# A change to a kernel

A Trainium2 kernel in Tile. Each change is traced through the code before it is run; then its result is given, and at the end why.

## The inputs

From the reference program:

~~~python
D_MODEL = 2048
BATCH = 1
SEQ = 256
DEPTH = 1
DEC_BATCH = 8
DEC_SEQ = 8
PAST_LEN = 2048
PAGE_SIZE = 128
N_META = 16
EPS = 1e-6
SSD_INNER = D_MODEL
SSD_HEADDIM = 64
SSD_HEADS = SSD_INNER // SSD_HEADDIM
SSD_GROUPS = 4
SSD_STATE = 128
SSD_CONV = 4
SSD_CHUNK = 128
SSD_CONV_DIM = SSD_INNER + 2 * SSD_GROUPS * SSD_STATE
POOL_WIDTH = D_MODEL
POOL_WINDOWS = (2, 4, 8, 16)
POOL_GROUPS = 4
POOL_GROUP_WIDTH = POOL_WIDTH // POOL_GROUPS
POOL_MAX = 16
N_BRANCH = 2
OFF_Z_SSD = 0
OFF_XBC = OFF_Z_SSD + SSD_INNER
OFF_DT = OFF_XBC + SSD_CONV_DIM
OFF_Z_POOL = OFF_DT + SSD_HEADS
OFF_U_POOL = OFF_Z_POOL + POOL_WIDTH
OFF_GATES = OFF_U_POOL + POOL_WIDTH
D_IN_PROJ = OFF_GATES + N_BRANCH * D_MODEL
kernel_name = "hybrid_ssd_pool_gated_decode_step"
_first_inputs = setup_inputs
_narrow_inputs = setup_inputs
~~~

The reference program's inputs, by name, type and shape:

~~~text
x_prompt: float32 [1, 256, 2048]
x_sample: float32 [8, 8, 2048]
state_conv: float32 [1, 8, 3, 3072]
state_ssm: float32 [1, 8, 32, 64, 128]
state_pool: float32 [1, 8, 15, 2048]
meta_tokens: float32 [16, 2048]
norm_w: float32 [1, 2048]
w_in: float32 [1, 2048, 13344]
conv_w: float32 [1, 4, 3072]
conv_b: float32 [1, 3072]
dt_bias: float32 [1, 32]
a_log: float32 [1, 32]
d_skip: float32 [1, 32]
ssd_norm_w: float32 [1, 2048]
w_proj_ssd: float32 [1, 2048, 2048]
pool_mix_w: float32 [1, 4, 512, 512]
pool_mix_b: float32 [1, 4, 512]
pool_scale: float32 [1, 2048]
w_proj_pool: float32 [1, 2048, 2048]
w_out: float32 [1, 2048, 2048]
final_norm_w: float32 [2048]
~~~

## The kernel

This version passes the check below. Parts that the changes do not touch are left out, as marked.

~~~python
from contextlib import ExitStack
import concourse.bass as bass
import concourse.tile as tile
from concourse import mybir
F32 = mybir.dt.float32
F32R = mybir.dt.float32r
AF = mybir.ActivationFunctionType
ALU = mybir.AluOpType
PSUM = bass.MemoryType.PSUM
DRAM = bass.MemoryType.DRAM
D = 2048
NMETA, SEQ, NSEQ, DEC = 16, 256, 8, 8
NP_, NS = NMETA + SEQ, NSEQ * DEC
T = NP_ + NS
TV = SEQ + NS
KT = 16
G, HPG, HD, NST = 4, 8, 64, 128
NH = G * HPG
EPS = 1e-6
RAWW = 3 + NP_ + NSEQ * (3 + DEC)
ACCW = RAWW - 3
UW = NP_ + NSEQ * (15 + DEC)
HW = 1024
TOK = ((0, 128), (128, 128), (256, 80))
CBC = ((0, 16, 272), (256, 128, 272), (400, 256, 336))
# ... lines 26 to 32 stand in the diff
STK = 40
SR = 3 * STK
T2 = NP_ - NMETA
_PC = {}
_o = 0
for _n, _w in (("norm_w", 16), ("conv_w", 96), ("conv_b", 24), ("d_skip", 16), ("ssd_norm_w", 16),
               ("pool_mix_b", 16), ("pool_scale", 16), ("final_w", 16), ("dt_bias", 32), ("a_log", 32)):
    _PC[_n] = (_o, _w)
    _o += _w
NPAR = _o
def _units():
# ... lines 44 to 46 left out
    for m in range(16):
        u.append(("br", m))
        if m + 4 < 16:
            u.append(("gs", m + 4))
    us = lambda g: [("u", 4 * g + i) for i in range(4)]
    zs = lambda g: [("zp", 4 * g + i) for i in range(4)]
    u += us(0) + us(1) + zs(0) + [("mix", 0)] + us(2) + zs(1) + [("mix", 1)] + us(3) + zs(2) + [("mix", 2)]
# ... lines 54 to 57 left out
def hybrid_step(tc, ctx, io):
    nc = tc.nc
    V, S, PE, GP, SY = nc.vector, nc.scalar, nc.tensor, nc.gpsimd, nc.sync
    cp = ctx.enter_context(tc.tile_pool(name="const", bufs=1))
    wp = ctx.enter_context(tc.tile_pool(name="wp", bufs=4))
    sp = ctx.enter_context(tc.tile_pool(name="slots", bufs=1))
    tp = ctx.enter_context(tc.tile_pool(name="tp", bufs=2))
    ps = ctx.enter_context(tc.tile_pool(name="ps", bufs=2, space=PSUM))
# ... lines 66 to 69 left out
    def slot(name, shape, dt=F32):
        tag = free_slots.pop(0)
        t = pool_of(tag).tile(shape, dt, tag=tag, name=name)
        live[name] = tag
        return t
# ... lines 75 to 77 left out
    def drop(*names):
        for n in names:
            free_slots.append(live.pop(n))
    scope = ExitStack()
    cv = scope.enter_context(tc.tile_pool(name="cv", bufs=2))
    par = cp.tile([128, NPAR], F32, name="par")
    ident = cp.tile([128, 128], F32, name="ident")
    ones = cp.tile([128, 128], F32, name="ones")
    cmask = cp.tile([128, CBW], F32, name="cmask")
    umask = cp.tile([SR, 13], F32, name="umask")
    ddU = cp.tile([SR, 2, NH], F32, name="ddU")
    sconv = cv.tile([128, 24, 24], F32, name="sconv", bufs=1)
    dtt = cp.tile([128, 3, NH], F32, name="dtt")
# ... lines 91 to 96 stand in the diff
    sched = {}
    now = [0]
    def at(q, f):
        assert q >= now[0]
        sched.setdefault(q, []).append(f)
    def later(d, f):
        at(now[0] + d, f)
    def tick(q):
        now[0] = q
        for f in sched.pop(q, ()):
            f()
        now[0] = q + 1
    raws = {}
    def load_w(i, h):
        t = wp.tile([128, HW], F32, tag="raw", name=f"raw{i}_{h}")
        SY.dma_start(out=t, in_=io["wall"][i, h])
        raws[i, h] = t
    whl = {}
    def prep_hi(i, h):
        r = raws[i, h]
        hi = wp.tile([128, HW], F32R, tag="hi", name=f"hi{i}_{h}")
        S.activation(hi, r, AF.Copy)
        whl[i, h] = hi
    def prep_lo(i, h):
        r, hi = raws.pop((i, h)), whl[i, h]
        lo = wp.tile([128, HW], F32R, tag="lo", name=f"lo{i}_{h}")
        V.tensor_tensor(out=lo, in0=r, in1=hi.bitcast(F32), op=ALU.subtract)
        whl[i, h] = (hi, lo)
# ... lines 125 to 145 stand in the diff
            load_w(*halves[nload[0]])
            nload[0] += 1
# ... lines 148 to 174 stand in the diff
        PE.matmul(acc[:, :n], lhsT=hi[:, c], rhs=bh, start=first, stop=False)
# ... lines 176 to 230 stand in the diff
            PE.transpose(pt[:n, 128 * i:128 * i + 128], draw[:, t0:t0 + n], ident)
        V.memset(drawT, 0.0)
# ... lines 233 to 266 stand in the diff
        def first():
            S.activation(a[:, a0:], r[:, a0:ACCW], AF.Identity, bias=pc("conv_b", c), scale=pc("conv_w", 4 * c))
        def taps():
            for k in range(1, 4):
                V.scalar_tensor_tensor(out=a[:, a0:], in0=r[:, a0 + k:k + ACCW], scalar=pc("conv_w", 4 * c + k), in1=a[:, a0:],
                                       op0=ALU.mult, op1=ALU.add)
# ... lines 273 to 284 stand in the diff
    def dt_chain():
        pm = slot("pm", [128, 3, T])
        sm = slot("sm", [128, 3, T])
        GP.dma_start(out=pm, in_=io["pmask"])
        GP.dma_start(out=sm, in_=io["smask"])
        wk = slot("dtw", [128, 4, T])
        dT = wk[0:32, 0, :]
        dd, ddT = wk[:, 1, 0:32], wk[0:32, 1, 32:112]
        ddR = wk[0:32, 2, 0:2 * SR]
        wk2 = wk[:, 2:4, :].rearrange("p a b -> p (a b)").rearrange("p (n c h) -> p n c h", c=3, h=NH)
        x, e, z, z2, q, dA, ea = (wk2[:, n] for n in range(7))
        ea = ea[:, 0, :]
        o, w = _PC["dt_bias"]
        bias = par[:, o:o + w]
        V.tensor_tensor(out=x, in0=drawT, in1=bias.unsqueeze(1).to_broadcast([128, 3, NH]), op=ALU.add)
        V.scalar_tensor_tensor(out=e, in0=x, scalar=-1.0, in1=x, op0=ALU.mult, op1=ALU.max)
        S.activation(e, e, AF.Exp, scale=-1.0)
        V.tensor_scalar(out=z, in0=e, scalar1=2.0, scalar2=None, op0=ALU.add)
        V.reciprocal(out=z, in_=z)
        V.tensor_tensor(out=z, in0=z, in1=e, op=ALU.mult)
        V.tensor_tensor(out=z2, in0=z, in1=z, op=ALU.mult)
        V.tensor_scalar(out=q, in0=z2, scalar1=2.0 / 15, scalar2=2.0 / 13, op0=ALU.mult, op1=ALU.add)
        for k in (11, 9, 7, 5, 3, 1):
            V.tensor_tensor(out=q, in0=q, in1=z2, op=ALU.mult)
            V.tensor_scalar(out=q, in0=q, scalar1=2.0 / k, scalar2=None, op0=ALU.add)
        V.tensor_tensor(out=q, in0=q, in1=z, op=ALU.mult)
        V.scalar_tensor_tensor(out=dtt, in0=x, scalar=0.0, in1=q, op0=ALU.max, op1=ALU.add)
        o, w = _PC["a_log"]
        S.activation(ea, par[:, o:o + w], AF.Exp)
        for i in range(3):
            V.scalar_tensor_tensor(out=dA[:, i, :], in0=dtt[:, i, :], scalar=-1.0, in1=ea, op0=ALU.mult, op1=ALU.mult)
        def pe():
            pt2 = ps.tile([128, 512], F32, tag="tr", name="ps_cum", bufs=NTR)
            pq = ps.tile([128, 512], F32, tag="tr", name="ps_cumT", bufs=NTR)
            for j, (mk, need) in enumerate(((pm, ((0, 1), (1,), (1, 2))), (sm, ((0, 1, 2), (1, 2), (2,))))):
                for i, (t0, n) in enumerate(TOK):
                    for s in need[i]:
                        sn = TOK[s][1]
                        PE.matmul(pt2[:n, 96 * j + 32 * i:96 * j + 32 * i + 32], lhsT=mk[:sn, s, t0:t0 + n],
                                  rhs=dA[:sn, s, :], start=(s == need[i][0]), stop=(s == need[i][-1]))
            for s, (s0, sn) in enumerate(TOK):
                PE.matmul(pq[:32, :T], lhsT=dA[:sn, s, :], rhs=pm[:sn, s, :], start=(s == 0), stop=(s == 2))
# ... lines 327 to 335 left out
            p = ps.tile([128, 512], F32, tag="tr", name="ps_dd", bufs=NTR)
# ... lines 337 to 340 left out
            p = ps.tile([128, 512], F32, tag="tr", name="ps_ddU", bufs=NTR)
# ... lines 342 to 352 left out
    def ssd_stages_of(g):
        sd = ssd["p"]
        Bg, Cg = Bs[:, g, :], Cs[:, g, :]
        st = {}
# ... lines 357 to 367 left out
        def s_cb():
            p = ps.tile([128, 512], F32, tag="tr", name=f"ps_cb{g}", bufs=NTR)
# ... lines 370 to 378 left out
            st["xdt"] = sd.tile([128, 3, 512], F32, tag="xdt", name=f"xdt{g}", bufs=1)
            st["E"] = sd.tile([128, HPG, NS], F32, tag="E", name=f"E{g}", bufs=1)
        def s_bt():
            pb = ps.tile([128, 512], F32, tag="tr", name=f"ps_bt{g}", bufs=NTR)
# ... lines 383 to 398 left out
            pb = ps.tile([128, 512], F32, tag="tr", name=f"ps_bu{g}", bufs=NTR)
# ... lines 400 to 417 left out
        def s_tr(i):
            def f():
                t0, n = TOK[i]
                p = ps.tile([128, 512], F32, tag="tr", name=f"ps_xt{g}_{i}", bufs=NTR)
                for c in range(4):
                    PE.transpose(p[:n, 128 * c:128 * c + 128], xs[g][:, c, t0:t0 + n], ident)
                later(1, lambda: V.tensor_tensor(
                    out=v8(st["xdt"][:n, i, :]), in0=v8(p[:n, :]),
                    in1=dtt[:n, i, h0:h0 + HPG].unsqueeze(2).to_broadcast([n, HPG, HD]), op=ALU.mult))
            return f
        def s_tu(hb):
            def f():
                p = ps.tile([128, 512], F32, tag="tr", name=f"ps_xu{g}_{hb}", bufs=NTR)
                for c in range(4):
                    PE.transpose(p[:SR, 128 * c:128 * c + 128], st["rep"][:, c, hb, :], ident)
                def post():
                    t = sd.tile([128, 512], F32, tag="xu", name=f"xu{g}_{hb}", bufs=1)
                    V.tensor_tensor(out=v8(t[:SR]), in0=v8(p[:SR, :]),
                                    in1=ddU[:, hb, h0:h0 + HPG].unsqueeze(2).to_broadcast([SR, HPG, HD]), op=ALU.mult)
                    r = sd.tile([SR, 512], F32R, tag=f"xr{hb}", name=f"xr{g}_{hb}", bufs=1)
                    def turn():
                        S.activation(r, t[:SR], AF.Copy)
                        S.activation(r, r.bitcast(F32), AF.Copy, scale=umask[:, 12:13])
                    later(1, turn)
                    later(2, lambda: V.scalar_tensor_tensor(out=r, in0=t[:SR], scalar=umask[:, 11:12], in1=r.bitcast(F32),
                                                            op0=ALU.mult, op1=ALU.add))
                    st["xr", hb] = r
                later(1, post)
            return f
        def s_dec(pr):
            def f():
                m = sd.tile([128, 2, CBW], F32, tag="M", name=f"M{g}_{pr}", bufs=3)
                b = st["bc", pr // 2]
                for e in range(2):
                    hh = 2 * pr + e
                    for i, (t0, n) in enumerate(TOK):
                        o, lo, hi = CBC[i]
                        V.tensor_scalar(out=m[:n, e, o:o + hi - lo], in0=b[:n, hh % 4, lo:hi],
                                        scalar1=act_[:n, i, h0 + hh:h0 + hh + 1], scalar2=0.0,
                                        op0=ALU.subtract, op1=ALU.min)
                def exps():
                    S.activation(m[:, :, 0:CB2], m[:, :, 0:CB2], AF.Exp)
                    S.activation(m[:80, :, CB2:CBW], m[:80, :, CB2:CBW], AF.Exp)
                    if pr % 2:
                        hf = pr // 2
                        S.activation(st["E"][:, 4 * hf:4 * hf + 4, :], b[:, :, NP_:T], AF.Exp)
                    if pr == 1:
                        later(1, lambda: bc_load(1))
                def times():
                    cb = st["cb"]
                    V.tensor_tensor(out=m[:, :, 0:CB2], in0=m[:, :, 0:CB2],
                                    in1=cb[:, 0:CB2].unsqueeze(1).to_broadcast([128, 2, CB2]), op=ALU.mult)
                    V.tensor_tensor(out=m[:80, :, CB2:CBW], in0=m[:80, :, CB2:CBW],
                                    in1=cb[:80, CB2:CBW].unsqueeze(1).to_broadcast([80, 2, 80]), op=ALU.mult)
                st["M", pr] = m
                later(1, exps)
                later(2, times)
# ... lines 475 to 480 left out
            p = ps.tile([128, 512], F32, tag="st", name=f"ps_st{g}")
# ... lines 482 to 488 left out
            def f():
                p = ps.tile([128, 512], F32, tag="tr", name=f"ps_y{g}_{c}", bufs=NTR)
                m = st["M", c]
                for i, (t0, n) in enumerate(TOK):
                    o, a, b = CBC[i]
                    for e in range(2):
                        hh = 2 * c + e
                        PE.matmul(p[64 * e:64 * e + 64, a:b], lhsT=st["xdt"][:n, i, 64 * hh:64 * hh + 64],
                                  rhs=m[:n, e, o:o + b - a], start=(i == 0), stop=(i == 2), skip_group_check=True)
                y = xs[g][:, c, NMETA:T]
                later(1, lambda: V.scalar_tensor_tensor(out=y, in0=y, scalar=pc("d_skip", 4 * g + c), in1=p[:, NMETA:T],
                                                        op0=ALU.mult, op1=ALU.add))
            return f
        def s_yoff1(hb):
            def f():
                p = ps.tile([128, 512], F32, tag="st", name=f"ps_yo{g}_{hb}")
                for j in range(4):
                    b = 4 * hb + j
                    PE.matmul(p[32 * j:32 * j + 32, :], lhsT=Cg[:, NP_ + 32 * hb:NP_ + 32 * hb + 32],
                              rhs=st["hin", b // 2][:, b % 2, :], start=True, stop=True, skip_group_check=True,
                              tile_position=(0, 32 * j))
                o = sd.tile([128, 512], F32, tag="yo", name=f"yo{g}_{hb}", bufs=2)
                later(1, lambda: S.activation(o, p, AF.Copy))
                st["yo", hb] = o
            return f
        def s_yoff2(hb):
            def f():
                p = ps.tile([128, 512], F32, tag="tr", name=f"ps_yt{g}_{hb}", bufs=NTR)
                o = st["yo", hb]
                for c in range(4):
                    PE.transpose(p[:, 128 * c:128 * c + 128], o[:, 128 * c:128 * c + 128], ident)
                def post():
                    t = sd.tile([128, 4, 4, DEC], F32, tag="yof", name=f"yof{g}_{hb}", bufs=1)
                    for e in range(2):
                        r = slice(64 * e, 64 * e + 64)
                        pa = p[r, :]
                        src = bass.AP(pa.tensor, pa.offset, [pa.ap[0], [128, 4], [40, 4], [1, DEC]])
                        E = st["E"][r].rearrange("p (c e) t -> p c e t", e=2)[:, :, e, 32 * hb:32 * hb + 32]
                        V.tensor_tensor(out=t[r], in0=src, in1=E.rearrange("p c (j t) -> p c j t", j=4), op=ALU.mult)
                    y = xs[g][:, :, NP_ + 32 * hb:NP_ + 32 * hb + 32]
                    V.tensor_tensor(out=y, in0=y, in1=t.rearrange("p c j t -> p c (j t)"), op=ALU.add)
                    if hb == 1:
                        ydone.add(g)
                later(1, post)
            return f
        def s_hdec(b):
            hv = v8(st["hin", b // 2][:, b % 2, :])
            E = st["E"][:, :, DEC * b + DEC - 1:DEC * b + DEC].to_broadcast([128, HPG, HD])
            GP.tensor_tensor(out=hv, in0=hv, in1=E, op=ALU.mult)
        def s_new(b):
            def f():
                p = ps.tile([128, 512], F32, tag="st", name=f"ps_hn{g}_{b}")
                k, j = (0, 1 + b) if b < 3 else (1, b - 3)
                PE.matmul(p, lhsT=st["bm", k][:, j, :], rhs=st["xr", k], start=True, stop=True)
                h = st["hin", b // 2][:, b % 2, :]
                later(1, lambda: V.tensor_tensor(out=h, in0=h, in1=p, op=ALU.add))
            return f
        def s_store(q):
            SY.dma_start(out=io["ossms"][2 * q:2 * q + 2, :, 512 * g:512 * g + 512].rearrange("b n f -> n b f"),
                         in_=st["hin", q])
        plan = [(0, s_load), (0, s_rep), (0, s_cb), (1, s_bt), (2, s_tr(0)), (3, s_tr(1)), (4, s_tr(2)), (3, s_dec(0)),
                (5, s_dec(1)), (5, s_bu), (6, s_tu(0)), (9, s_tu(1)), (8, s_yoff1(0)), (10, s_yoff1(1)), (8, s_y(0)),
                (10, s_y(1)), (10, s_dec(2)), (12, s_dec(3)), (15, s_y(2)), (17, s_y(3)), (20, s_xde), (20, s_yoff2(0)),
                (21, s_yoff2(1)), (25, s_pstate)]
        plan += [(4 + q // 2 + q // 2, lambda q=q: hin_load(q)) for q in range(4)]
        plan += [(15 + b // 2, lambda b=b: s_hdec(b)) for b in range(8)]
        plan += [((16,17,20,21,23,24,26,27)[b], s_new(b)) for b in range(8)]
        plan += [(20 + 3 * q, lambda q=q: s_store(q)) for q in range(4)]
# ... lines 557 to 590 stand in the diff
        y = xs[g][:, :, NMETA:T]
        S.activation(h, y, AF.Copy)
        yh.append(h)
        yl.append(l)
        def low():
            V.tensor_tensor(out=l, in0=y, in1=h.bitcast(F32), op=ALU.subtract)
            drop(f"xs{g}")
        later(1, low)
    pool = {}
    def u_evac(m, acc):
        g, c = divmod(m, 4)
        u = extra["t"].tile([128, UW], F32, tag="u", name=f"u{m}")
# ... lines 603 to 610 stand in the diff
            pool["pl", g] = slot(f"pml{g}", [128, 4, TV], F32R)
        h, l = pool["ph", g][:, c, :], pool["pl", g][:, c, :]
        def means():
            s, lo = u, ULO[g]
            for lv in range(g + 1):
                n = extra["t"].tile([128, UW], F32, tag=f"ps{lv % 2}", name=f"ps{m}_{lv}", bufs=1)
                d = 1 << lv
                V.tensor_tensor(out=n[:, lo + d:UW], in0=s[:, lo + d:UW], in1=s[:, lo:UW - d], op=ALU.add)
                s, lo = n, lo + d
            pl = tp.tile([128, TV], F32, tag="t1", name=f"pl{m}")
            w = 1.0 / (2 << g)
            V.scalar_tensor_tensor(out=pl[:, 0:SEQ], in0=s[:, NMETA:NP_], scalar=w, in1=u[:, NMETA:NP_],
                                   op0=ALU.mult, op1=ALU.subtract)
            V.scalar_tensor_tensor(out=pl[:, SEQ:].rearrange("p (b j) -> p b j", b=NSEQ),
                                   in0=s[:, NP_:].rearrange("p (b j) -> p b j", b=NSEQ)[:, :, 15:], scalar=w,
                                   in1=us[:, :, 15:], op0=ALU.mult, op1=ALU.subtract)
            later(1, lambda: S.activation(h, pl, AF.Copy))
            later(2, lambda: V.tensor_tensor(out=l, in0=pl, in1=h.bitcast(F32), op=ALU.subtract))
        later(1, means)
    def zp_evac(m, acc):
# ... lines 631 to 637 stand in the diff
        if c == 0:
            ph[g] = slot(f"ph{g}", [128, 4, TV], F32R)
            pl_[g] = slot(f"pl{g}", [128, 4, TV], F32R)
        t = extra["t"].tile([128, TV], F32, tag="gs", name=f"mx{m}", bufs=5)
        S.activation(t, acc[:, 0:TV], AF.Identity, bias=pbs[:, m:m + 1], scale=pc("pool_scale", m))
        later(1, lambda: V.tensor_tensor(out=t, in0=t, in1=pool["z", g][:, c, :], op=ALU.mult))
        later(2, lambda: S.activation(ph[g][:, c, :], t, AF.Copy))
        def low():
            V.tensor_tensor(out=pl_[g][:, c, :], in0=t, in1=ph[g][:, c, :].bitcast(F32), op=ALU.subtract)
            if c == 3:
                drop(f"zp{g}", f"pmh{g}", f"pml{g}")
        later(3, low)
# ... lines 650 to 656 stand in the diff
        if c == 0:
            m1[q] = slot(f"m1{q}", [128, 4, TV])
        V.tensor_tensor(out=m1[q][:, c, :], in0=acc[:, 0:TV], in1=gates.pop(m), op=ALU.mult)
    def gp_evac(m, acc):
# ... lines 661 to 667 stand in the diff
            mh[q] = slot(f"mh{q}", [128, 4, TV], F32R)
            ml[q] = slot(f"ml{q}", [128, 4, TV], F32R)
        t = tp.tile([128, TV], F32, tag="t1", name=f"bpt{m}")
        V.tensor_tensor(out=t, in0=acc[:, 0:TV], in1=gpv[q][:, c, :], op=ALU.mult)
        V.tensor_tensor(out=t, in0=t, in1=m1[q][:, c, :], op=ALU.add)
        later(1, lambda: S.activation(mh[q][:, c, :], t, AF.Copy))
        later(2, lambda: V.tensor_tensor(out=ml[q][:, c, :], in0=t, in1=mh[q][:, c, :].bitcast(F32), op=ALU.subtract))
        if c == 3:
            drop(f"gp{q}", f"m1{q}")
    hn = {}
    fin = {}
    def wo_evac(m, acc):
        q, c = divmod(m, 4)
        y = hn[q][:, c, :]
        V.tensor_tensor(out=y, in0=y, in1=acc[:, 0:TV], op=ALU.add)
        def square():
            if m == 0:
                fin["ss"] = tp.tile([128, TV], F32, tag="ss", name="fss", bufs=1)
                S.activation(fin["ss"], y, AF.Square)
            else:
                sq = tp.tile([128, TV], F32, tag="t2", name=f"fsq{m}")
                S.activation(sq, y, AF.Square)
                fin["sq"] = sq
                if m < 15:
                    later(1, lambda: V.tensor_tensor(out=fin["ss"], in0=fin["ss"], in1=sq, op=ALU.add))
            S.activation(y, y, AF.Copy, scale=pc("final_w", m))
        if m < 15:
            later(1, square)
        else:
            square()
    VT = (0, 128, 192)
    def fin_sum(which, first):
        if first:
            fin["ps"] = ps.tile([128, 512], F32, tag="tr", name="ps_fin", bufs=NTR)
# ... lines 702 to 710 stand in the diff
        w = whl[i, qq // 2]
        n = TV
        for kk in range(4 * (qq % 2), 4 * (qq % 2) + 4):
            if kind == "mix":
                k = kk % 4
                half_k(acc[qq], w, kk, pool["ph", idx][:, k, :], pool["pl", idx][:, k, :], TV, k == 0, k == 3)
                continue
            k = 8 * (qq // 2) + kk
            if kind == "br":
                bh, bl = oper(yh, yl, k)
            elif kind == "bp":
                bh, bl = oper(ph, pl_, k)
            elif kind == "wo":
                bh, bl = oper(mh, ml, k)
# ... lines 725 to 732 stand in the diff
    V.tensor_tensor(out=pbs, in0=par[:, _PC["pool_mix_b"][0]:_PC["pool_mix_b"][0] + 16],
# ... lines 734 to 752 stand in the diff
        at(4 * NU0 + (6, 12, 16)[j], lambda j=j: dts[j]())
    first = {}
    for i, (kind, idx) in enumerate(UNITS):
        first.setdefault((kind, idx), i)
    for g in range(G):
        at(4 * first["z", 4 * g + 3] + 9, lambda g=g: norm_group(g))
    def late():
        scope.close()
        extra["p"] = ctx.enter_context(tc.tile_pool(name="slots2", bufs=1))
        free_slots.extend(f"x{j}" for j in range(10))
        extra["t"] = ctx.enter_context(tc.tile_pool(name="tp2", bufs=2))
        drop("Bs", "Cs")
# ... lines 765 to 773 stand in the diff
            for g in range(G):
                for d, f in ssd_stages_of(g):
                    at(SSD_AT + SSD_STEP * g + d, f)
        if (kind, idx) == ("gs", 0):
            late()
        if (kind, idx) == ("u", 0):
            drop(*[n for q in range(4) for n in (f"yh{q}", f"yl{q}")])
        if (kind, idx) == ("bp", 0):
            drop(*[n for q in range(4) for n in (f"xh{q}", f"xl{q}")])
        if (kind, idx) == ("wo", 0):
            drop(*[n for q in range(4) for n in (f"ph{q}", f"pl{q}")])
            for q in range(4):
                hn[q] = slot(f"hn{q}", [128, 4, TV])
                SY.dma_start(out=hn[q], in_=io["xT"][:, 4 * q:4 * q + 4, NMETA:T])
# ... lines 788 to 794 stand in the diff
                if n < len(halves):
                    prep_hi(*halves[n])
            else:
# ... lines 798 to 809 stand in the diff
                warm = tp.tile([128, 1], F32, tag="f3", name="warm", bufs=1)
                S.activation(warm, ones[:, 0:1], AF.Sqrt)
                V.tensor_copy(out=pbs[:, 0:1], in_=warm)
    wo_evac(15, acc)
    fin_sum("sq", False)
    v, t, r = (tp.tile([128, 3], F32, tag=f"f{j}", name=f"fin{j}", bufs=1) for j in range(3))
    V.tensor_scalar(out=v, in0=fin["ps"][:, 0:3], scalar1=1.0 / D, scalar2=EPS, op0=ALU.mult, op1=ALU.add)
    S.activation(t, v, AF.Sqrt)
    V.reciprocal(out=r, in_=t)
    V.tensor_tensor(out=t, in0=r, in1=r, op=ALU.mult)
    V.scalar_tensor_tensor(out=t, in0=t, scalar=-0.5, in1=v, op0=ALU.mult, op1=ALU.mult)
    V.scalar_tensor_tensor(out=r, in0=t, scalar=1.5, in1=r, op0=ALU.add, op1=ALU.mult)
    dg = tp.tile([128, 3, 128], F32, tag="dg", name="dg", bufs=1)
    p = ps.tile([128, 512], F32, tag="st", name="ps_r")
    for i, t0 in enumerate(VT):
        V.tensor_scalar(out=dg[:, i, :], in0=ident, scalar1=r[:, i:i + 1], scalar2=None, op0=ALU.mult)
        PE.matmul(p[:, t0:t0 + 128], lhsT=ones, rhs=dg[:, i, :], start=True, stop=True)
    for a, b in ((0, 1), (1, 2), (2, 4), (4, 7), (7, 8), (8, 11), (11, 12), (12, 14), (14, 16)):
        y = hn[a // 4][:, a % 4:a % 4 + b - a, :]
        V.tensor_tensor(out=y, in0=y, in1=p[:, :TV].unsqueeze(1).to_broadcast([128, b - a, TV]), op=ALU.mult)
        SY.dma_start(out=io["oy"][:, a:b, :], in_=y)
def _masks():
    import numpy as np
    s = np.arange(T)
    seg = np.where(s < NP_, -1, (s - NP_) // DEC)
    same = seg[:, None] == seg[None, :]
    a, t = s[:, None], s[None, :]
    mid = NP_ // 2
# ... lines 838 to 842 left out
    def rows(m):
        o = np.zeros((128, 3, T), np.float32)
        for i, (t0, n) in enumerate(TOK):
            o[:n, i] = m[t0:t0 + n]
        return o
    cm = np.zeros((128, CBW), np.float32)
    for i, (t0, n) in enumerate(TOK):
        o, lo, hi = CBC[i]
        cm[:n, o:o + hi - lo] = causal[t0:t0 + n, lo:hi]
# ... lines 852 to 862 left out
def kernel(**inputs):
# ... lines 864 to 869 left out
    xT = np.ascontiguousarray(x.T.reshape(KT, 128, T).transpose(1, 0, 2))
# ... lines 871 to 891 left out
    par = np.concatenate([pieces[k] for k in _PC], 1)
    sconv = a["state_conv"][0].reshape(NSEQ, 3, 24, 128).transpose(3, 2, 0, 1).reshape(128, 24, 24)
# ... lines 894 to 896 left out
    wdt = w_in[:, 5120:5152].reshape(KT, 128, NH).transpose(1, 0, 2)
# ... lines 898 to 904 left out
    io = {k: nc.dram_tensor(k, v.shape, F32, kind="ExternalInput").ap() for k, v in ins.items()}
    io.update({k: nc.dram_tensor(k, v, F32, kind="ExternalOutput").ap() for k, v in outs.items()})
# ... lines 907 to 923 left out
~~~

## The check

Each version is built for the chip and then run in the instruction-level simulator with its race detector on. The run must end, and the outputs must be finite and agree with the reference within bounds. A version can fail by a data race, a semaphore race, a deadlock, NaN or inf, wrong values, a read of memory that it has not written, or a refusal by the build. The simulator fills memory that was never written with NaN and refuses most reads of bytes that still belong to an earlier tile. Tile gives a tile its slot at its first write; tiles of one tag take their slots in the order in which the code first writes them, while other ready work may be reordered; a deadlock over slots is found when the kernel is built. The race detector takes semaphore waits and drains, with what follows from them, as order. Queue order serves between TensorE's matmuls and transposes, except in the row-tile case below; on another engine it does not order a compute instruction's write after an earlier compute instruction's read, whatever the distance. It also counts as data races, when nothing orders them, two engines on one PSUM bank and 32-partition quadrant, reads included; two matmuls from different row tiles of one tiling mode into one bank and quadrant; and two Pool instructions in which different Q7 cores both read or both write the same 16 partitions, the cores being counted from each operand's start partition. A wait on an engine's compute instruction covers its earlier compute instructions. Most reads of SBUF or PSUM bytes last written under another tensor's name are refused, padding included.

## Change 1, to the kernel above

~~~diff
--- before.py
+++ after.py
@@ -26,7 +26,7 @@
 CBW = 480
 CB2 = 400
 NU0 = 8
-NACC, NTR, NWARM = 3, 3, 10
+NACC, NTR, NWARM = 3, 3, 16
 SSD_AT, SSD_STEP = 52, 24
 ULO = (14, 12, 8, 0)
 CLO = 12
@@ -91,6 +91,7 @@
     act_ = cp.tile([128, 3, NH], F32, name="acum")
     dend = cp.tile([128, 3, NH], F32, name="dend")
     pbs = cp.tile([128, 16], F32, name="pbs")
+    rstd = cp.tile([128, T], F32, name="rstd_x")
     def pc(name, i):
         o, _ = _PC[name]
         return par[:, o + i:o + i + 1]
@@ -125,21 +126,33 @@
     def prep(i, h):
         prep_hi(i, h)
         prep_lo(i, h)
-    def rsqrt(out, ss, n, name):
-        v = tp.tile([128, n], F32, tag="nv", name=f"nv{name}", bufs=1)
-        t = tp.tile([128, n], F32, tag="nt", name=f"nt{name}", bufs=1)
+    def spread_rstd(ss, n, scale, name, done):
+        at_ = (0, 128, n - 128)
+        p = ps.tile([128, 512], F32, tag="st", name=f"ps_sum{name}")
+        for i, t0 in enumerate(at_):
+            PE.matmul(p[:, i:i + 1], lhsT=ss[:, t0:t0 + 128], rhs=ones[:, 0:1], start=True, stop=True, skip_group_check=True)
+        v, t, r = (tp.tile([128, 3], F32, tag=f"f{j}", name=f"sr{name}{j}", bufs=1) for j in range(3))
+        dg = tp.tile([128, 3, 128], F32, tag="dg", name=f"dg{name}", bufs=1)
         def f1():
-            V.tensor_scalar(out=v, in0=ss, scalar1=n_scale[name[0]], scalar2=EPS, op0=ALU.mult, op1=ALU.add)
+            V.tensor_scalar(out=v, in0=p[:, 0:3], scalar1=scale, scalar2=EPS, op0=ALU.mult, op1=ALU.add)
             S.activation(t, v, AF.Sqrt)
         def f2():
-            V.reciprocal(out=out, in_=t)
-            V.tensor_tensor(out=t, in0=out, in1=out, op=ALU.mult)
+            V.reciprocal(out=r, in_=t)
+            V.tensor_tensor(out=t, in0=r, in1=r, op=ALU.mult)
             V.scalar_tensor_tensor(out=t, in0=t, scalar=-0.5, in1=v, op0=ALU.mult, op1=ALU.mult)
-            V.scalar_tensor_tensor(out=out, in0=t, scalar=1.5, in1=out, op0=ALU.add, op1=ALU.mult)
-        return f1, f2
-    n_scale = {"i": 1.0 / D, "g": 1.0 / 512, "f": 1.0 / D}
+            V.scalar_tensor_tensor(out=r, in0=t, scalar=1.5, in1=r, op0=ALU.add, op1=ALU.mult)
+            for i in range(3):
+                V.tensor_scalar(out=dg[:, i, :], in0=ident, scalar1=r[:, i:i + 1], scalar2=None, op0=ALU.mult)
+        def f3():
+            q = ps.tile([128, 512], F32, tag="st", name=f"ps_rs{name}")
+            for i, t0 in enumerate(at_):
+                PE.matmul(q[:, t0:t0 + 128], lhsT=ones, rhs=dg[:, i, :], start=True, stop=True, skip_group_check=True)
+            later(1, lambda: done(q))
+        later(1, f1)
+        later(2, f2)
+        later(3, f3)
     NU = len(UNITS)
-    halves = [(i, h) for i in range(NU) for h in range(2)]
+    halves = [(0, 0), (1, 0), (0, 1), (1, 1)] + [(i, h) for i in range(2, NU) for h in range(2)]
     nload = [0]
     def load_to(n):
         while nload[0] < min(n, len(halves)):
@@ -148,27 +161,31 @@
     start = ExitStack()
     s0 = start.enter_context(tc.tile_pool(name="start", bufs=1))
     wdt = s0.tile([128, KT, NH], F32, name="wdt")
-    xg = [slot(f"x{q}", [128, 4, T]) for q in range(4)]
-    sq = [slot(f"sq{q}", [128, 4, T]) for q in range(4)]
-    wh = [s0.tile([128, 4, T], F32R, name=f"wh{q}") for q in range(4)]
-    wl = [s0.tile([128, 4, T], F32R, name=f"wl{q}") for q in range(4)]
+    xg = [s0.tile([128, 4, T], F32, name=f"x{q}") for q in range(4)]
+    sq = [s0.tile([128, 4, T], F32, name=f"sq{q}") for q in range(4)]
+    wh = [slot(f"xh{q}", [128, 4, T], F32R) for q in range(4)]
+    wl = [slot(f"xl{q}", [128, 4, T], F32R) for q in range(4)]
     SY.dma_start(out=par, in_=io["par"])
     load_to(1)
     SY.dma_start(out=xg[0][:, 0:2, :], in_=io["xT"][:, 0:2, :])
     SY.dma_start(out=xg[0][:, 2:4, :], in_=io["xT"][:, 2:4, :])
+    load_to(2)
+    SY.dma_start(out=xg[1], in_=io["xT"][:, 4:8, :])
     SY.dma_start(out=wdt, in_=io["wdt"])
-    SY.dma_start(out=xg[1], in_=io["xT"][:, 4:8, :])
-    load_to(2)
-    for q in range(2, 4):
-        SY.dma_start(out=xg[q], in_=io["xT"][:, 4 * q:4 * q + 4, :])
+    load_to(3)
+    SY.dma_start(out=xg[2], in_=io["xT"][:, 8:12, :])
     load_to(4)
+    SY.dma_start(out=xg[3], in_=io["xT"][:, 12:16, :])
+    SY.dma_start(out=ident, in_=io["ident"])
+    SY.dma_start(out=sconv, in_=io["sconv"])
+    load_to(5)
+    SY.dma_start(out=umask, in_=io["umask"])
+    SY.dma_start(out=cmask, in_=io["cmask"])
+    load_to(7)
     V.memset(ones, 1.0)
     warm = ps.tile([128, 512], F32, tag="st", name="ps_warm")
     for j in range(NWARM):
         PE.matmul(warm[:, 0:128], lhsT=ones, rhs=ones, start=(j == 0), stop=(j == NWARM - 1))
-    V.tensor_copy(out=pbs, in_=warm[:, 0:16])
-    o = _PC["norm_w"][0]
-    GP.tensor_tensor(out=wdt, in0=wdt, in1=par[:, o:o + 16].unsqueeze(2).to_broadcast([128, KT, NH]), op=ALU.mult)
     def half_k(acc, w, kk, bh, bl, n, first, last):
         hi, lo = w
         c = slice(128 * kk, 128 * kk + 128)
@@ -176,55 +193,69 @@
         PE.matmul(acc[:, :n], lhsT=hi[:, c], rhs=bl, start=False, stop=False)
         PE.matmul(acc[:, :n], lhsT=lo[:, c], rhs=bh, start=False, stop=last)
     psd = ps.tile([128, 512], F32, tag="tr", name="ps_dt0", bufs=NTR)
-    acc0 = ps.tile([128, 512], F32, tag="acc", name="acc0", bufs=NACC)
-    prep(0, 0)
-    for q in range(4):
-        if q == 2:
-            prep(0, 1)
+    acc2 = [ps.tile([128, 512], F32, tag="acc", name=f"acc{j}", bufs=NACC) for j in range(2)]
+    o = _PC["norm_w"][0]
+    def split_hi(q):
         for c in range(4):
             k = 4 * q + c
             if c:
                 S.activation(wh[q][:, c, :], xg[q][:, c, :], AF.Copy, scale=pc("norm_w", k))
             else:
                 V.tensor_scalar(out=wh[q][:, c, :], in0=xg[q][:, c, :], scalar1=pc("norm_w", k), scalar2=None, op0=ALU.mult)
+    def split_lo(q):
         for c in range(4):
-            k = 4 * q + c
-            V.scalar_tensor_tensor(out=wl[q][:, c, :], in0=xg[q][:, c, :], scalar=pc("norm_w", k),
+            V.scalar_tensor_tensor(out=wl[q][:, c, :], in0=xg[q][:, c, :], scalar=pc("norm_w", 4 * q + c),
                                    in1=wh[q][:, c, :].bitcast(F32), op0=ALU.mult, op1=ALU.subtract)
-        if q < 2:
-            GP.tensor_tensor(out=sq[q], in0=xg[q], in1=xg[q], op=ALU.mult)
+    for q in range(4):
+        h = q // 2
+        if q == 0:
+            prep_hi(0, 0)
+            split_hi(0)
+            prep_hi(1, 0)
+            split_lo(0)
+            prep_lo(0, 0)
+            V.tensor_copy(out=pbs, in_=warm[:, 0:16])
+            prep_lo(1, 0)
+            V.tensor_tensor(out=wdt, in0=wdt, in1=par[:, o:o + 16].unsqueeze(2).to_broadcast([128, KT, NH]), op=ALU.mult)
         else:
-            S.activation(sq[q], xg[q], AF.Square)
-        for k in range(4 * q, 4 * q + 4):
-            half_k(acc0, whl[0, q // 2], k % 8, wh[q][:, k % 4, :], wl[q][:, k % 4, :], T, k == 0, k == 15)
+            split_hi(q)
+            if q < 3:
+                prep_hi(q - 1, 1)
+            split_lo(q)
+            if q < 3:
+                prep_lo(q - 1, 1)
+        for part in range(3):
+            for u in range(2):
+                w = whl[u, h]
+                for c in range(4):
+                    k = 4 * q + c
+                    cc = slice(128 * (k % 8), 128 * (k % 8) + 128)
+                    PE.matmul(acc2[u][:, :T], lhsT=w[part // 2][:, cc], rhs=(wl if part == 1 else wh)[q][:, c, :],
+                              start=(k == 0 and part == 0), stop=(k == 15 and part == 2))
         for c in range(4):
-            k = 4 * q + c
-            PE.matmul(psd[32 * c:32 * c + 32, :T], lhsT=wdt[:, k, :], rhs=xg[q][:, c, :], start=(q == 0), stop=(q == 3),
-                      skip_group_check=True, tile_position=(0, 32 * c))
-        if q == 1:
-            GP.tensor_tensor(out=sq[0], in0=sq[0], in1=sq[1], op=ALU.add)
-        if q > 0:
-            r = sq[q if q > 1 else 0]
-            GP.tensor_tensor(out=r[:, 0:2, :], in0=r[:, 0:2, :], in1=r[:, 2:4, :], op=ALU.add)
-            GP.tensor_tensor(out=r[:, 0, :], in0=r[:, 0, :], in1=r[:, 1, :], op=ALU.add)
-    GP.dma_start(out=sconv, in_=io["sconv"])
-    GP.dma_start(out=ident, in_=io["ident"])
-    GP.dma_start(out=cmask, in_=io["cmask"])
-    GP.dma_start(out=umask, in_=io["umask"])
-    rstd = tp.tile([128, T], F32, tag="rstd", name="rstd", bufs=1)
+            PE.matmul(psd[32 * c:32 * c + 32, :T], lhsT=wdt[:, 4 * q + c, :], rhs=xg[q][:, c, :], start=(q == 0),
+                      stop=(q == 3), skip_group_check=True, tile_position=(0, 32 * c))
+    for u in range(2):
+        for h in range(2):
+            whl.pop((u, h))
+    prep_hi(2, 0)
+    for q in range(4):
+        S.activation(sq[q], xg[q], AF.Square)
+    prep_hi(2, 1)
+    prep_lo(2, 0)
+    for d, e in ((0, 1), (2, 3), (0, 2)):
+        V.tensor_tensor(out=sq[d], in0=sq[d], in1=sq[e], op=ALU.add)
+    ss = sq[0]
+    V.tensor_tensor(out=ss[:, 0:2, :], in0=ss[:, 0:2, :], in1=ss[:, 2:4, :], op=ALU.add)
+    V.tensor_tensor(out=ss[:, 0, :], in0=ss[:, 0, :], in1=ss[:, 1, :], op=ALU.add)
+    prep_lo(2, 1)
     draw = s0.tile([128, T], F32, name="draw")
     drawT = cp.tile([128, 3, NH], F32, name="drawT")
     def rstd_make():
-        pst = ps.tile([128, 512], F32, tag="st", name="ps_rms")
-        for q in (0, 2, 3):
-            PE.matmul(pst[:, :T], lhsT=ones, rhs=sq[q][:, 0, :], start=(q == 0), stop=(q == 3))
-        for f in rsqrt(rstd, pst[:, :T], T, "i"):
-            f()
-        V.tensor_tensor(out=draw, in0=psd[:, :T], in1=rstd, op=ALU.mult)
-        drop("sq0", "sq1", "sq2", "sq3")
-        for q in range(4):
-            xh.append(slot(f"xh{q}", [128, 4, T], F32R))
-            xl.append(slot(f"xl{q}", [128, 4, T], F32R))
+        def done(p):
+            S.activation(rstd, p[:, :T], AF.Copy)
+            V.tensor_tensor(out=draw, in0=psd[:, :T], in1=rstd, op=ALU.mult)
+        spread_rstd(ss[:, 0, :], T, 1.0 / D, "x", done)
     def draw_turn():
         pt = ps.tile([128, 512], F32, tag="tr", name="ps_dt", bufs=NTR)
         for i, (t0, n) in enumerate(TOK):
@@ -233,34 +264,19 @@
         for i, (t0, n) in enumerate(TOK):
             V.tensor_reduce(out=drawT[:n, i, :], in_=pt[:n, 128 * i:128 * i + 128].rearrange("p (c h) -> p h c", c=4),
                             axis=mybir.AxisListType.X, op=ALU.add)
-    xh, xl = [], []
-    def xnorm(k):
-        q, c = divmod(k, 4)
-        x = xg[q][:, c, :]
-        V.scalar_tensor_tensor(out=x, in0=x, scalar=pc("norm_w", k), in1=rstd, op0=ALU.mult, op1=ALU.mult)
-        def low():
-            GP.tensor_tensor(out=xl[q][:, c, :], in0=x, in1=xh[q][:, c, :].bitcast(F32), op=ALU.subtract)
-            if c == 3:
-                drop(f"x{q}")
-        later(1, lambda: S.activation(xh[q][:, c, :], x, AF.Copy))
-        later(2, low)
     Bs = slot("Bs", [128, G, T])
     Cs = slot("Cs", [128, G, T])
     xs = {}
     prompt = lambda a: a[:, 0:NP_]
-    def conv(c, acc, dst, raw=False, lo=0):
+    def conv(c, acc, dst, lo=0):
         r = cv.tile([128, RAWW], F32, tag="rawf", name=f"rawf{c}")
         rs = r[:, 3 + NP_:].rearrange("p (b j) -> p b j", b=NSEQ)
         if not lo:
             GP.memset(r[:, 0:3], 0.0)
-        GP.tensor_copy(out=rs[:, :, 0:3], in_=sconv[:, c, :].rearrange("p (b j) -> p b j", b=NSEQ))
+        S.activation(rs[:, :, 0:3], sconv[:, c, :].rearrange("p (b j) -> p b j", b=NSEQ), AF.Copy)
         v = lambda t, e: t[:, NP_ - e:T - e].rearrange("p (b j) -> p b j", b=NSEQ)
-        if raw:
-            V.tensor_tensor(out=r[:, 3 + lo:3 + NP_], in0=acc[:, 0:NP_ - lo], in1=rstd[:, lo:NP_], op=ALU.mult)
-            V.tensor_tensor(out=rs[:, :, 3:], in0=v(acc, lo), in1=v(rstd, 0), op=ALU.mult)
-        else:
-            S.activation(r[:, 3 + lo:3 + NP_], acc[:, 0:NP_ - lo], AF.Copy)
-            S.activation(rs[:, :, 3:], v(acc, lo), AF.Copy)
+        V.tensor_tensor(out=r[:, 3 + lo:3 + NP_], in0=acc[:, 0:NP_ - lo], in1=rstd[:, lo:NP_], op=ALU.mult)
+        V.tensor_tensor(out=rs[:, :, 3:], in0=v(acc, lo), in1=v(rstd, 0), op=ALU.mult)
         later(1, lambda: SY.dma_start(out=io["oconv"][c], in_=r[:, NP_:RAWW]))
         a = cv.tile([128, ACCW], F32, tag="cacc", name=f"cacc{c}")
         a0 = lo + 3 if lo else 0
@@ -273,12 +289,9 @@
         def silu():
             S.activation(dst[:, a0:NP_], a[:, a0:NP_], AF.Silu)
             S.activation(dst[:, NP_:T].rearrange("p (b j) -> p b j", b=NSEQ), samp(a), AF.Silu)
-        if raw:
-            later(1, first)
-        else:
-            first()
-        later(2 if raw else 1, taps)
-        later(3 if raw else 2, silu)
+        later(1, first)
+        later(2, taps)
+        later(3, silu)
     def samp(a):
         return bass.AP(a.tensor, a.offset + NP_ + 3, [a.ap[0], [11, NSEQ], [1, DEC]])
     acT = dr.tile([NH, T], F32, name="acT")
@@ -557,34 +570,32 @@
         return sorted(plan, key=lambda p: p[0])
     gn = {}
     yh, yl = [], []
+    def times_rstd(t, acc):
+        V.tensor_tensor(out=t, in0=acc[:, 0:TV], in1=rstd[:, NMETA:T], op=ALU.mult)
     def z_evac(m, acc):
         g, c = divmod(m, 4)
         assert g in ydone
         sz = tp.tile([128, TV], F32, tag="t1", name=f"sz{m}")
-        S.activation(sz, acc[:, 0:TV], AF.Silu)
+        times_rstd(sz, acc)
         y = xs[g][:, c, NMETA:T]
-        later(1, lambda: V.tensor_tensor(out=y, in0=y, in1=sz, op=ALU.mult))
+        later(1, lambda: S.activation(sz, sz, AF.Silu))
+        later(2, lambda: V.tensor_tensor(out=y, in0=y, in1=sz, op=ALU.mult))
         if c == 0:
             gn[g] = tp.tile([128, TV], F32, tag="ss", name=f"ss{g}", bufs=1)
-            later(2, lambda: S.activation(gn[g], y, AF.Square))
+            later(3, lambda: S.activation(gn[g], y, AF.Square))
         else:
             def square():
                 sq = tp.tile([128, TV], F32, tag="t2", name=f"sqy{m}")
                 S.activation(sq, y, AF.Square)
                 later(1, lambda: GP.tensor_tensor(out=gn[g], in0=gn[g], in1=sq, op=ALU.add))
-            later(2, square)
+            later(3, square)
     def norm_group(g):
-        p = ps.tile([128, 512], F32, tag="st", name=f"ps_gn{g}")
-        PE.matmul(p[:, :TV], lhsT=ones, rhs=gn[g], start=True, stop=True)
-        def scale():
+        def scale(r):
             for c in range(4):
                 y = xs[g][:, c, NMETA:T]
-                V.scalar_tensor_tensor(out=y, in0=y, scalar=pc("ssd_norm_w", 4 * g + c), in1=r, op0=ALU.mult, op1=ALU.mult)
-        r = tp.tile([128, TV], F32, tag="rstd", name=f"rg{g}", bufs=1)
-        f1, f2 = rsqrt(r, p[:, :TV], TV, f"g{g}")
-        later(1, f1)
-        later(2, f2)
-        later(4, scale)
+                V.scalar_tensor_tensor(out=y, in0=y, scalar=pc("ssd_norm_w", 4 * g + c), in1=r[:, :TV], op0=ALU.mult,
+                                       op1=ALU.mult)
+        spread_rstd(gn[g], TV, 1.0 / 512, f"g{g}", scale)
     def y_split(g):
         h = slot(f"yh{g}", [128, 4, TV], F32R)
         l = slot(f"yl{g}", [128, 4, TV], F32R)
@@ -603,8 +614,9 @@
         us = u[:, NP_:].rearrange("p (b j) -> p b j", b=NSEQ)
         SY.dma_start(out=us[:, :, 0:15], in_=io["spool"][m].rearrange("p (b j) -> p b j", b=NSEQ))
         lo = ULO[g]
-        S.activation(u[:, lo:NP_], acc[:, 0:NP_ - lo], AF.Copy)
-        S.activation(us[:, :, 15:], acc[:, NP_ - lo:T - lo].rearrange("p (b j) -> p b j", b=NSEQ), AF.Copy)
+        V.tensor_tensor(out=u[:, lo:NP_], in0=acc[:, 0:NP_ - lo], in1=rstd[:, lo:NP_], op=ALU.mult)
+        V.tensor_tensor(out=us[:, :, 15:], in0=acc[:, NP_ - lo:T - lo].rearrange("p (b j) -> p b j", b=NSEQ),
+                        in1=rstd[:, NP_:T].rearrange("p (b j) -> p b j", b=NSEQ), op=ALU.mult)
         later(1, lambda: SY.dma_start(out=io["opool"][m], in_=u[:, 256:UW]))
         if c == 0:
             pool["ph", g] = slot(f"pmh{g}", [128, 4, TV], F32R)
@@ -631,7 +643,9 @@
         g, c = divmod(m, 4)
         if c == 0:
             pool["z", g] = slot(f"zp{g}", [128, 4, TV])
-        S.activation(pool["z", g][:, c, :], acc[:, 0:TV], AF.Silu)
+        t = pool["z", g][:, c, :]
+        times_rstd(t, acc)
+        later(1, lambda: S.activation(t, t, AF.Silu))
     ph, pl_ = {}, {}
     def mix_evac(g, c, acc):
         m = 4 * g + c
@@ -650,7 +664,8 @@
     gates, m1, mh, ml, gpv = {}, {}, {}, {}, {}
     def gs_evac(m, acc):
         t = extra["t"].tile([128, TV], F32, tag="gs", name=f"gs{m}", bufs=5)
-        S.activation(t, acc[:, 0:TV], AF.Sigmoid)
+        times_rstd(t, acc)
+        later(1, lambda: S.activation(t, t, AF.Sigmoid))
         gates[m] = t
     def br_evac(m, acc):
         q, c = divmod(m, 4)
@@ -661,7 +676,9 @@
         q, c = divmod(m, 4)
         if c == 0:
             gpv[q] = slot(f"gp{q}", [128, 4, TV])
-        S.activation(gpv[q][:, c, :], acc[:, 0:TV], AF.Sigmoid)
+        t = gpv[q][:, c, :]
+        times_rstd(t, acc)
+        later(1, lambda: S.activation(t, t, AF.Sigmoid))
     def bp_evac(m, acc):
         q, c = divmod(m, 4)
         if c == 0:
@@ -702,9 +719,6 @@
         for i, t0 in enumerate(VT):
             PE.matmul(fin["ps"][:, i:i + 1], lhsT=fin[which][:, t0:t0 + 128], rhs=ones[:, 0:1], start=first and i == 0,
                       stop=not first, skip_group_check=True)
-    def xoper(k, full):
-        a = slice(0, T) if full else slice(NMETA, T)
-        return xh[k // 4][:, k % 4, a], xl[k // 4][:, k % 4, a]
     def oper(hs, ls, k):
         return hs[k // 4][:, k % 4, :], ls[k // 4][:, k % 4, :]
     def quarter_mm(i, qq, acc, kind, idx):
@@ -725,8 +739,7 @@
             else:
                 lo = {"B": 0, "C": CLO, "xs": 0, "u": ULO[idx // 4]}.get(kind, NMETA)
                 n = T - lo
-                a, b = (wh, wl) if i < NU0 else (xh, xl)
-                bh, bl = a[k // 4][:, k % 4, lo:T], b[k // 4][:, k % 4, lo:T]
+                bh, bl = wh[k // 4][:, k % 4, lo:T], wl[k // 4][:, k % 4, lo:T]
             half_k(acc, w, kk, bh, bl, n, k == 0, k == 15)
         if qq % 2:
             whl.pop((i, qq // 2))
@@ -734,19 +747,18 @@
                     in1=par[:, _PC["pool_scale"][0]:_PC["pool_scale"][0] + 16], op=ALU.mult)
     def evac(i, kind, idx, acc):
         if kind == "B":
-            conv(16 + idx, acc, Bs[:, idx, :], i < NU0)
+            conv(16 + idx, acc, Bs[:, idx, :])
         elif kind == "C":
-            conv(20 + idx, acc, Cs[:, idx, :], i < NU0, CLO)
+            conv(20 + idx, acc, Cs[:, idx, :], CLO)
         elif kind == "xs":
             if idx % 4 == 0:
                 xs[idx // 4] = slot(f"xs{idx // 4}", [128, 4, T])
             conv(idx, acc, xs[idx // 4][:, idx % 4, :])
         else:
             dict(z=z_evac, gs=gs_evac, br=br_evac, u=u_evac, zp=zp_evac, gp=gp_evac, bp=bp_evac, wo=wo_evac)[kind](idx, acc)
-    at(7, rstd_make)
-    at(11, draw_turn)
-    for k in range(KT):
-        at(8 + 5 * k // 4, lambda k=k: xnorm(k))
+    now[0] = 8
+    at(9, rstd_make)
+    at(15, draw_turn)
     dts = []
     at(4 * NU0 + 1, lambda: dts.extend(dt_chain()))
     for j in range(3):
@@ -765,9 +777,12 @@
         SY.dma_start(out=io["opold"], in_=io["spold"])
         for g in range(4):
             at(4 * first["gs", 0] + 10 + g, lambda g=g: y_split(g))
-    prep(*halves[2])
-    load_to(7)
+    prep(*halves[6])
+    load_to(11)
     for i, (kind, idx) in enumerate(UNITS):
+        if i < 2:
+            at(14 + 2 * i, lambda i=i, k=kind, j=idx: evac(i, k, j, acc2[i]))
+            continue
         if i == NU0:
             start.close()
             ssd["p"] = scope.enter_context(tc.tile_pool(name="ssd", bufs=1))
@@ -788,7 +803,7 @@
         if kind == "mix":
             acc = [ps.tile([128, 512], F32, tag="tr" if c < 3 else "acc", name=f"acc{i}_{c}", bufs=3) for c in range(4)]
         else:
-            acc = acc0 if i == 0 else ps.tile([128, 512], F32, tag="acc", name=f"acc{i}", bufs=NACC)
+            acc = ps.tile([128, 512], F32, tag="tr" if i == 3 else "acc", name=f"acc{i}", bufs=NACC)
         for qq in range(4):
             if qq % 2 == 0:
                 n = 2 * i + qq // 2 + 3
@@ -798,12 +813,11 @@
                 if n < len(halves):
                     prep_lo(*halves[n])
                 load_to(n + 5)
-            if i:
-                quarter_mm(i, qq, acc, kind, idx)
+            quarter_mm(i, qq, acc, kind, idx)
             if kind == "mix":
                 at(4 * i + qq + 1, lambda g=idx, c=qq, a=acc: mix_evac(g, c, a[c]))
             elif qq == 3 and (kind, idx) != ("wo", 15):
-                at(max(4 * i + 4, 8 + i), lambda i=i, k=kind, j=idx, a=acc: evac(i, k, j, a))
+                at(max(4 * i + 4, 14 + 2 * i), lambda i=i, k=kind, j=idx, a=acc: evac(i, k, j, a))
             tick(4 * i + qq)
             if (kind, idx, qq) == ("wo", 15, 2):
                 fin_sum("ss", True)
~~~

### Trace

1. Hunks in order.
 - NWARM goes from 10 to 16: more matmuls into `warm`, tag "st".
 - `rstd` becomes a const tile [128, 336].
 - `rsqrt` becomes `spread_rstd`: tags "st", f0-f2, "dg".
 - `halves` is reordered for units 0 and 1.
 - `xg`/`sq` move to pool "start", `wh`/`wl` to slots `xh`/`xl`. Loads are reordered, with `load_to(7)` early.
 - Units 0 and 1 run together into `acc2`, and the `wdt` multiply moves from Pool to Vector.
 - Squares come later, and `rstd_make` goes through `spread_rstd`.
 - `xnorm` is removed; conv, z, u, zp, gs and gp multiply by `rstd` when evacuating.
 - Ticks start at 8, unit 3 uses tag "tr", and evacuations come at `max(4 * i + 4, 14 + 2 * i)`.

2. Weight order. `halves` is (0,0), (1,0), (0,1), (1,1), (2,0), (2,1), (3,0), ..., so index 2i+h holds from i=2. q=0 prepares (0,0) and (1,0); q=1 prepares (0,1); q=2 prepares (1,1). Matmuls with `h = q // 2` first need h=1 at q=2, when both exist. Then (2,0) and (2,1) are prepared and `prep(*halves[6])` takes (3,0). At i=2, qq=0, n=7 is (3,1); at qq=2, n=8 is (4,0). No half is skipped or popped twice.

3. Can seven early loads deadlock on the four "raw" slots? Load 5, (2,0), needs the slot of (0,0), whose readers `prep_hi(0, 0)` and `prep_lo(0, 0)` stand later in the code. They need only raw (0,0), already issued, and free "hi" and "lo" slots. Load 6 waits on the readers of (1,0). Load 7 waits on (0,1), prepared at q=1 on Scalar and Vector. What precedes those on their queues reads `par`, `xg[0]`, `xg[1]`, `wdt` and `warm`; every such DMA precedes load 5 on the same queue. Even in strict queue order the waits resolve. `umask` and `cmask`, behind load 5, are not read by those preps. After `load_to(11)`, indices 7 to 10 are live: four.

4. "hi" and "lo" slots. The first four halves fill four; (2,0), (2,1), (3,0) and (3,1) follow the matmuls of units 0 and 1. Index 8 reuses the slot of (2,0) at qq=2, after quarters 0 and 1 were traced. No cycle.

5. PSUM "acc": `acc2` holds two and unit 2 the third. Unit 3 goes to "tr", beside `psd`; `ps_dt` takes the third "tr" at tick 15. Unit 4 first writes at tick 16; unit 0 is evacuated at 14. Unit 5 writes at 20, unit 1 is evacuated at 16; unit 6 writes at 24, unit 2 is evacuated at 18. Unit 3 is evacuated at 20. Each release precedes its next user.

6. Is `rstd` written before its first read? `at(9, rstd_make)` writes `ps_sum`; f1 runs at 10, f2 at 11, f3 at 12, `done` at 13. The first conv evacuation reads `rstd` at 14, and `draw_turn` at 15 reads `draw` from 13. `now[0] = 8` precedes these calls, so `assert q >= now[0]` holds. The first tick is 4*2+0 = 8, so no scheduled entry is skipped.

7. `spread_rstd` by numbers. For n=336 the starts are 0, 128, 208; for n=320 they are 0, 128, 192. Each sum matmul writes 128 partitions of one column, so `p[:, 0:3]` is complete. Three `start=True` groups share one bank; the Trainium skill's PSUM page says such a matmul clears bits and not data, and each group is a single matmul, so earlier columns survive. The ones-by-diagonal matmuls cover 0-127, 128-255 and 208-335, and the overlap gets the same values by overwrite. TensorE writes land in issue order. Newton's step gives r*(1.5 - 0.5*v*r*r), as before.

8. Tags "st" (two buffers): `warm`, `ps_sumx`, then `ps_rsx` in `warm`'s slot after `V.tensor_copy(out=pbs, in_=warm[:, 0:16])`. In `norm_group`, `ps_sum` is free after f1 and `ps_rs` after `scale`; neither waits on a later "st" tile. f0-f2 and "dg" have one buffer each, and the calls are units apart.

9. Units 0 and 1 arithmetic. Parts 0, 1, 2 give hi*wh, hi*wl, lo*wh via `w[part // 2]`. Start is at k=0, part 0; stop at k=15, part 2, the last in issue order for each bank. `psd` uses four column tiles in one row tile, with start at q=0 in each quadrant. `wdt` is scaled on Vector before these matmuls.

10. Sum of squares: 0+=1, 2+=3, 0+=2, then columns 0:2 += 2:4, then 0 += 1. All sixteen blocks are counted, from raw `xg`, which nothing overwrites now.

11. Is any projection left without `rstd`? The x units are B, C, xs, z, u, zp, gs and gp; each evacuation multiplies. br, bp, wo and mix use other operands. Offsets agree: conv C uses `rstd[:, 12:272]` against `acc[:, 0:260]`; u uses `rstd[:, lo:NP_]`; the rest use `rstd[:, NMETA:T]`, 320 columns. Each Vector instruction has one PSUM input.

12. Delayed activations. z: Silu at +1, product at +2, square at +3, add at +4, that is 4i+8 for late units; `norm_group` is at 4i+9. zp: Silu lands at 4i+5, while mix's first product is at 4i+6 and column 3 is read later. gs is consumed units later. gp's Sigmoid is at 4i+5; a bp of even the next unit evacuates at 4i+8. `scale` still lands 4 ticks after `norm_group`, as `later(4, scale)` did, so `y_split` keeps its order.

13. Lifetimes. `start.close()` comes at unit 8, tick 32; `xg`, `sq` and `draw` are last used by tick 15. `wh`/`wl` live in slots named `xh`/`xl`, and the unchanged drop at ("bp", 0) finds them. Slots held early fall from eight plus later xh/xl to eight plus Bs and Cs. conv's "rawf" and "cacc" have two buffers at two-tick spacing: r0 is last read at 16, r2 written at 18.

14. Space: pool "start" swaps eight tiles for eight of equal size; const gains 1344 bytes and tp loses "rstd", "nv" and "nt". It shrinks.

15. Legality: Pool loses work and touches no PSUM; the `sconv` copy goes to Scalar, SBUF to SBUF. `ident` is loaded before f2 reads it.

16. Weighing: no fault was found. The riskiest new access is load 5's write into the "raw" slot of (0,0) ahead of its readers in code; it closes because `prep_lo(0, 0)` depends only on earlier loads. Next is `rstd` read at tick 14, closed by `done` at 13. The forecast is a pass, with residual risk in slot handling and in the lines left out.

Verdict before the run: it passes the check (chance of passing: 83 in 100).

### Result

The version passed the check. It also gave the right result on a Trainium2 chip.

## Why change 1 passed

A near version read memory that it had not written, or went out of bounds:

~~~text
RuntimeError: Attempt to read data for sbuf tensor rstd_x_88 (id: 17) accessed memory that's uninitialized
~~~

From that version to this one:

~~~diff
--- before.py
+++ after.py
@@ -759,5 +759,5 @@
     now[0] = 8
     at(9, rstd_make)
-    at(14, draw_turn)
+    at(15, draw_turn)
     dts = []
     at(4 * NU0 + 1, lambda: dts.extend(dt_chain()))
@@ -782,5 +782,5 @@
     for i, (kind, idx) in enumerate(UNITS):
         if i < 2:
-            at(12 + 2 * i, lambda i=i, k=kind, j=idx: evac(i, k, j, acc2[i]))
+            at(14 + 2 * i, lambda i=i, k=kind, j=idx: evac(i, k, j, acc2[i]))
             continue
         if i == NU0:
@@ -818,5 +818,5 @@
                 at(4 * i + qq + 1, lambda g=idx, c=qq, a=acc: mix_evac(g, c, a[c]))
             elif qq == 3 and (kind, idx) != ("wo", 15):
-                at(max(4 * i + 4, 12 + 2 * i), lambda i=i, k=kind, j=idx, a=acc: evac(i, k, j, a))
+                at(max(4 * i + 4, 14 + 2 * i), lambda i=i, k=kind, j=idx, a=acc: evac(i, k, j, a))
             tick(4 * i + qq)
             if (kind, idx, qq) == ("wo", 15, 2):
~~~

`rstd` is now filled by a chain of ticks, and the evacuations read it. `at(9, rstd_make)` runs `spread_rstd` at tick 9, f1 runs at 10, f2 at 11 and f3 at 12. `later(1, lambda: done(q))` inside f3 then puts `S.activation(rstd, p[:, :T], AF.Copy)` at 13. Every input projection's evacuation now multiplies by `rstd`, and for units 0 and 1 it is placed by `at(14 + 2 * i, ...)`, so the first evacuation's read is issued at 14, one tick after the write.

The near version had `at(12 + 2 * i, ...)` there. Unit 0's evacuation was thus issued at tick 12, before `done` at 13. Unit 1's, at 14, came after it. A read that the code places before the only write has no earlier write to depend on, so it meets bytes never written. The message names `rstd_x_88` as uninitialized, which fits; the reading instruction is not named, but unit 0's evacuation is the only reader that the code places before `done`.

The deciding rule is the checker's refusal of a read of unwritten memory, stated by the message; the tick arithmetic comes from the code.

The trace in hindsight. Step 6 decided it: `done` at 13, first evacuation at 14. The near version breaks exactly that order. Step 16 put load 5 first and `rstd` second; the one-tick margin was the real edge, and it was closed by the right line.

Step 13 is false in "fall from eight plus later xh/xl": the old kernel held x, sq, Bs and Cs, ten slots, then fourteen once the four sq were dropped and xh and xl taken. The new one holds ten, so the conclusion stands.

Step 11 is false in "the rest use `rstd[:, NMETA:T]`": B and xs go through `conv` with `lo` 0 and use `rstd[:, 0:NP_]` and `rstd[:, NP_:T]`, all 336 columns. Their offsets agree too, so its conclusion stands.

The result settles the "raw" slot order of step 3, the PSUM rotation of step 5 and the delayed Silu and Sigmoid reads of step 12 for this version.

To carry over. When a change turns a value computed at once into a chain of delayed steps, add up the chain's ticks and check that the earliest reader is issued after the final write.
